# A change to a kernel

A Trainium2 kernel in Tile for eight cores. Each change is traced through the code before it is run; then its result is given, and at the end why.

## The inputs

From the reference program:

~~~python
D_MODEL = 1024
BATCH = 1
SEQ = 2048
DEPTH = 1
GLA_HEADS = 4
GLA_DK = 64
GLA_DV = 128
GLA_GATE_RANK = 16
GLA_GATE_TAU = 16.0
GLA_CHUNK = 64
GLA_QK = GLA_HEADS * GLA_DK
GLA_V = GLA_HEADS * GLA_DV
ATTN_HEADS = 8
ATTN_HEAD_DIM = 64
ATTN_DIM = ATTN_HEADS * ATTN_HEAD_DIM
DILATED_PAIRS = ((128, 1), (512, 4), (2048, 16))
ATTN_BLOCK = 128
MIX_WIDTH = GLA_V + ATTN_DIM
IN_SPLITS = (GLA_QK, GLA_QK, GLA_V, GLA_V, GLA_GATE_RANK, ATTN_DIM, ATTN_DIM, ATTN_DIM)
IN_WIDTH = sum(IN_SPLITS)
D_FF = 2816
CONV_WIDTH = 3
N_MOD = 6
EPS = 1e-6
kernel_name = "hybrid_gla_dilated_attn_convffn_block"
_drawn_inputs = setup_float32
def setup_float32(seed: int = 0) -> dict:
    key = jax.random.key(0)
    ks = jax.random.split(key, 17)
    f32 = jnp.float32
    L = DEPTH
    def nrm(k, shape, scale):
        return jax.random.normal(k, shape, f32) * scale
    return {
        "x": nrm(ks[0], (BATCH, SEQ, D_MODEL), 1.0),
        "c": nrm(ks[1], (BATCH, D_MODEL), 1.0),
        "w_ada": nrm(ks[2], (L, D_MODEL, N_MOD * D_MODEL), 0.5 * D_MODEL ** -0.5),
        "b_ada": nrm(ks[3], (L, N_MOD * D_MODEL), 0.02),
        "norm1_g": 1.0 + nrm(ks[4], (L, D_MODEL), 0.02),
        "w_in": nrm(ks[5], (L, D_MODEL, IN_WIDTH), D_MODEL ** -0.5),
        "gla_w_gate": nrm(ks[6], (L, GLA_GATE_RANK, GLA_QK), GLA_GATE_RANK ** -0.5),
        "gla_b_gate": nrm(ks[7], (L, GLA_QK), 0.02),
        "gla_norm_g": 1.0 + nrm(ks[8], (L, GLA_DV), 0.02),
        "q_norm_g": 1.0 + nrm(ks[9], (L, ATTN_HEAD_DIM), 0.02),
        "k_norm_g": 1.0 + nrm(ks[10], (L, ATTN_HEAD_DIM), 0.02),
        "w_out": nrm(ks[11], (L, MIX_WIDTH, D_MODEL), MIX_WIDTH ** -0.5),
        "norm2_g": 1.0 + nrm(ks[12], (L, D_MODEL), 0.02),
        "w_up": nrm(ks[13], (L, D_MODEL, 2 * D_FF), D_MODEL ** -0.5),
        "conv_w": nrm(ks[14], (L, CONV_WIDTH, 2 * D_FF), CONV_WIDTH ** -0.5),
        "conv_b": nrm(ks[15], (L, 2 * D_FF), 0.02),
        "w_down": nrm(ks[16], (L, D_FF, D_MODEL), D_FF ** -0.5),
    }
def setup_float32(seed=0):
    import zlib
    import numpy as np
    out = dict(_drawn_inputs(seed))
    spreads = {}
    factors = {'norm1_g': 8.0,
     'gla_b_gate': 8.0,
     'gla_norm_g': 8.0,
     'q_norm_g': 8.0,
     'k_norm_g': 8.0,
     'norm2_g': 8.0,
     'conv_b': 8.0}
    for name, (base, spread) in spreads.items():
        noise = np.random.default_rng([zlib.crc32(name.encode()), seed]).standard_normal(out[name].shape)
        drawn = base * np.exp(spread * noise) if base else spread * noise
        out[name] = __import__('jax').numpy.asarray(drawn.astype(out[name].dtype))
    for name, factor in factors.items():
        out[name] = (out[name] * factor).astype(out[name].dtype)
    return out
def setup_inputs():
    return {k: jnp.asarray(v).astype(jnp.bfloat16) for k, v in setup_float32(0).items()}
~~~

## The kernel

This version passes the check below. Parts that the changes do not touch are left out, as marked.

~~~python
import numpy as np
import ml_dtypes
import concourse.bass as bass
from concourse import mybir, dve_ops
from concourse.libnrt import PhysicalAddress, get_dma_mask_from_physical, logical_to_physical_core_id
BF = mybir.dt.bfloat16
F32 = mybir.dt.float32
ALU = mybir.AluOpType
ACT = mybir.ActivationFunctionType
AX = mybir.AxisListType
EPS = 1e-6
NEG = -1e30
ONE2 = float(np.uint32(0x3F803F80).view(np.float32))
GROUPS = [list(range(8))]
DIL = (1, 4, 16)
def input_shard_spec():
    a4 = ("core_a", "core_b")
    return {
        "gla_w_gate": (None, None, a4),
        "gla_b_gate": (None, a4),
    }
def _consts():
# ... lines 23 to 42 left out
    misc = np.zeros((128, 128 + 4 + 16 + 128 + 256), np.float32)
# ... lines 44 to 49 left out
    delta = np.zeros((16, 16), np.float32)
    delta[np.arange(16), np.arange(16)] = 1.0
# ... lines 52 to 54 left out
def kernel(tc, ins, outs):
# ... lines 56 to 69 left out
    LNEXP = "natural_log_exp_and_others"
    H = slice(64, 128)
    L = slice(0, 64)
    from contextlib import ExitStack
    top = ExitStack()
    with top:
# ... lines 76 to 78 left out
        XP = xtp.enter_context(tc.sbuf_pool(name="xtp", bufs=1, side="right"))
        EP = early.enter_context(tc.sbuf_pool(name="early", bufs=1, side="right"))
        man = ExitStack()
        ET = mybir.EngineType
        man.enter_context(tc.manual_schedule(engines={ET.PE, ET.Activation, ET.DVE, ET.Pool, ET.SP}))
        ps_stack = ExitStack()
        PS = ps_stack.enter_context(tc.psum_pool(name="ps1", bufs=8))
        def bank(dt=F32, shape=None):
            return PS.tile(shape or [128, 512], dt, name="bank")
        xw = keep.tile([128, 2, 1024], BF, name="xw")
        xh = keep.tile([4, 1024], BF, name="xh")
        svA = EP.tile([18, 128], BF, name="svA")
        svA2 = EP.tile([4, 128], BF, name="svA2")
        sv1 = EP.tile([128, 128], BF, name="sv1")
        sv2 = EP.tile([128, 128], BF, name="sv2")
        wglr = EP.tile([128, 8, 16], BF, name="wglr")
        wq = XP.tile([128, 8, 128], BF, name="wq")
        wk = XP.tile([128, 8, 128], BF, name="wk")
        wv = XP.tile([128, 8, 128], BF, name="wv")
        wadb = XP.tile([128, 8, 512], BF, name="wadb")
        wada = wadb[:, :, 0:256]
        misc = keep.tile([128, 532], BF, name="misc")
        ident = misc[:, 0:128]
        wgate = keep.tile([16, 256], BF, name="wgate")
        flag = keep.tile([128, 1], F32, name="flag")
        delta = keep.tile([16, 16], F32, name="delta")
        modT = keep.tile([128, 48], F32, name="modT")
        mod = modT[:]
        KP = ((0, 2), (2, 4), (4, 8))
        XTs = [XP.tile([128, 8, k1 - k0, 128], BF, name=f"XT{i}") for i, (k0, k1) in enumerate(KP)]
        XT1 = XP.tile([128, 8, 8, 128], BF, name="XT3")
        def xt(a, g, k):
            i = min(k // 2, 2)
            return XT1[:, 4 * g:4 * g + 4, k, :] if a else XTs[i][:, 4 * g:4 * g + 4, k - KP[i][0], :]
        GL = XP.tile([16, 8, 256], BF, name="GL")
        rs = keep.tile([128, 8, 260], BF, name="rs")
        xT = keep.tile([128, 8, 2, 130], BF, name="xT")
        def rows(t, r0, ap, n, eng):
            eng.dma_start(out=t[r0:r0 + n, :], in_=ap.rearrange("o (r f) -> (o r) f", f=128))
        w_ada = ins["w_ada"][0]
# ... lines 119 to 126 left out
        def load_qk(t, a0, g0):
            nc.sync.dma_start(out=t[:, :, 0:64], in_=w_in[:, bass.ds(pid * 64 + a0, 64)].rearrange(ra, p=128))
            nc.sync.dma_start(out=t[:, :, 64:128], in_=w_in[:, bass.ds(hh * 64 + g0, 64)].rearrange(ra, p=128))
# ... lines 130 to 136 left out
        epsb = keep.tile([128, 1], F32, name="epsb")
        nc.gpsimd.memset(epsb[:], EPS)
        ss = keep.tile([128, 3], F32, name="ss")
# ... lines 140 to 142 left out
        vec1 = keep.tile([128, 118], F32, name="vec1")
        vec2 = keep.tile([128, 94], F32, name="vec2")
        vecA = keep.tile([128, 14], F32, name="vecA")
        cond = keep.tile([128, 8], BF, name="cond")
        bias = keep.tile([128, 3], F32, name="bias")
        gq = keep.tile([128, 1], F32, name="gq")
        g1 = keep.tile([128, 8], F32, name="g1")
        sh1 = keep.tile([128, 8], BF, name="sh1")
        mod2 = keep.tile([128, 2], F32, name="mod2")
        mod4 = keep.tile([128, 4], F32, name="mod4")
        dg = EP.tile([128, 2, 128], BF, name="dg")
        ssb = keep.tile([128, 2], F32, name="ssb")
        send = keep.tile([128, 2, 8, 130], BF, name="send")
        yh = send[0:4, :, :, :].rearrange("p a b t -> p (a b t)")[:, 0:1024]
        yT = [EP.tile([128, 8, 128], BF, name=f"yT{a}") for a in range(2)]
        yTh = keep.tile([128, 8, 4], BF, name="yTh")
        glo = EP.tile([16, 256], BF, name="glo")
        ws = [XP.tile([128, 8, 128], BF, name=f"ws{i}") for i in range(3)]
# ... lines 161 to 163 left out
        PP = attn.enter_context(tc.sbuf_pool(name="pre", bufs=1, side="left", reuse_waits="tile"))
        masks = PP.tile([128, 2, 256], BF, name="masks")
        sel = PP.tile([128, 20, 128], BF, name="sel")
        zer = keep.tile([128, 1], BF, name="zer")
        qA = PP.tile([128, 2048], BF, name="qA")
        kA = PP.tile([128, 2048], BF, name="kA")
        hO = PP.tile([128, 8, 2, 130], BF, name="gsq")
        kV = PP.tile([128, 16, 4, 128], BF, name="kV")
        Sb = PP.tile([128, 16, 128], BF, name="Sb")
        wr = [PP.tile([128, 4, 512], BF, name=n) for n in ("Asb", "S")]
# ... lines 174 to 176 left out
        cc = coll.enter_context(tc.collective(replica_groups=GROUPS, shared_outs=[modT[:, 0:16], *(t[:] for t in XTs), XT1[:], GL[:]], sems=6))
# ... lines 178 to 184 left out
        csg = keep.tile([128, 8], F32, name="csg")
# ... lines 186 to 191 left out
        def diag(a):
            nc.vector.tensor_scalar(dg[:, a, :], ident, ss[:, a:a + 1], None, ALU.mult)
        def norm_t(a, banks):
            res = []
            for i in range(2):
                tp = banks[i][:].rearrange("p (k t) -> p k t", t=128)
                for k in range(4):
                    nc.tensor.matmul(tp[:, k, :], lhsT=xw[:, a, 512 * i + 128 * k:512 * i + 128 * k + 128], rhs=dg[:, a, :], start=k == 0, stop=k == 3)
                res.append(tp)
            return res
# ... lines 202 to 213 left out
        def late_rows():
            nc.gpsimd.dma_start(out=sv2[89:90, 0:64], in_=ins["q_norm_g"][:, :])
            nc.gpsimd.dma_start(out=sv2[93:94, :].rearrange("p (z f) -> p z f", z=2), in_=ins["gla_b_gate"][:, :].unsqueeze(1).to_broadcast([1, 2, 64]))
            nc.gpsimd.dma_start(out=sv2[90:91, 0:64], in_=ins["k_norm_g"][:, :])
            nc.gpsimd.dma_start(out=sv2[91:93, 64:128], in_=ins["gla_norm_g"].rearrange("o (r f) -> (o r) f", f=64))
        def gather(t, src, i):
            incx.append(cc.remote_dma_broadcast_einops(t[:].rearrange("p r k t -> p r (k t)"), src.rearrange("p k t -> p (k t)"), remote_sem=cc.sems[1 + i], repeat="R p f -> S p R f"))
        def evac(i):
            (nc.scalar.copy if i % 2 else nc.vector.tensor_copy)(yT[0][:, 2 * i:2 * i + 2, :], tp0[i // 2][:, 2 * (i % 2):2 * (i % 2) + 2, :])
# ... lines 223 to 238 left out
        def s4b(i, w):
            return s4[i][:].bitcast(BF).rearrange("p (k t) -> p k t", t=w)
        def pp_part(ks, kgs=(("k", 0), ("k", 1), ("q", 0), ("q", 1))):
            if True:
                for key, g in kgs:
                    for k in range(*ks):
                        nc.tensor.matmul(pproj[key, g][:], lhsT=(wks if key == "k" else wqs)[:, k, :], rhs=xt(0, g, k), start=k == 0, stop=k == 7)
        def raw_t(a):
            tp = s4b(3 - a, 128)
            for k in range(8):
                nc.tensor.transpose(tp[:, k, :], xw[:, a, 128 * k:128 * k + 128], ident)
        def raw_c(a):
            nc.scalar.copy(xT[:, :, a, 2:130], s4b(3 - a, 128))
        def raw_h():
            tp = s4b(3, 4)
            for k in range(8):
                nc.tensor.transpose(tp[:, k, :], xh[0:4, 128 * k:128 * k + 128], ident[0:4, 0:4])
            nc.scalar.copy(xT[:, :, :, 0:2], tp[:, 0:8, :].rearrange("p k (a t) -> p k a t", a=2))
# ... lines 257 to 263 left out
        cc.wait_inc(cc.sems[0], inc_m, acquire=[modT[:, 0:16]])
# ... lines 265 to 268 left out
        def scale_w(z):
            ks = slice(4 * z, 4 * z + 4)
            for i, w in ((0, wk), (1, wq)):
                nc.vector.tensor_tensor(ws[i][:, ks, :], w[:, ks, :], g1[:, ks].unsqueeze(2).to_broadcast([128, 4, 128]), ALU.mult)
                if z == 0 and i == 0:
                    diag(1)
        scale_w(0)
        def bias_qk():
            bp = pproj["q", 1]
            for i, w in enumerate((wk, wq)):
                for k in range(8):
                    nc.tensor.matmul(bp[:, i:i + 1], lhsT=w[:, k, :], rhs=sh1[:, k:k + 1], start=k == 0, stop=k == 7)
            nc.vector.tensor_copy(bias[:, 0:2], bp[:, 0:2])
        def own_h(a):
            for k in range(8):
                e = nc.gpsimd if (k + a) % 2 else nc.vector
                e.tensor_scalar(hO[:, k, a, 2:130], yT[a][:, k, :], g1[:, k:k + 1], mod[:, k:k + 1], ALU.mult, ALU.add)
        def vecs():
            tps = s4[3][:].bitcast(BF)
            nc.tensor.transpose(tps[:, 0:128], sv1[:, :], ident)
            nc.tensor.transpose(tps[:, 128:256], sv2[:, :], ident)
            nc.tensor.transpose(tps[:, 256:260], svA2[:, :], ident[0:4, 0:4])
            nc.vector.tensor_copy(vecA[:, 10:14], tps[:, 256:260])
            nc.vector.tensor_copy(vec1[:], tps[:, 0:118])
            nc.vector.tensor_copy(vec2[:], tps[:, 128:128 + 94])
            nc.vector.tensor_scalar(gq[:], vec2[:, 89:90], 0.125, None, ALU.mult)
# ... lines 295 to 314 left out
        def halo_a():
            nc.vector.scalar_tensor_tensor(yh, xh[:], 1.0 / 1024, xh[:], ALU.mult, ALU.mult, accum_out=ss[0:4, 2:3])
            nc.scalar.activation(ss[0:4, 2:3], ss[0:4, 2:3], ACT.Ln, bias=epsb[0:4, :])
            nc.scalar.activation(ss[0:4, 2:3], ss[0:4, 2:3], ACT.Exp, scale=-0.5)
            nc.vector.tensor_scalar(yh, xh[:], ss[0:4, 2:3], None, ALU.mult)
        def halo():
            tp = bank(BF, [128, 8, 4])
            for k in range(8):
                nc.tensor.transpose(tp[:, k, :], yh[0:4, 128 * k:128 * k + 128], ident[0:4, 0:4])
            nc.vector.tensor_copy(yTh[:], tp[:])
            nc.vector.tensor_tensor(yTh[:], yTh[:], g1[:].unsqueeze(2).to_broadcast([128, 8, 4]), ALU.mult)
            for a in range(2):
                nc.vector.tensor_tensor(hO[:, :, a, 0:2], yTh[:, :, 2 * a:2 * a + 2], mod[:, 0:8].unsqueeze(2).to_broadcast([128, 8, 2]), ALU.add)
        AP_ = attn.enter_context(tc.sbuf_pool(name="attn", bufs=1, side="left", reuse_waits="tile"))
        qraw = AP_.tile([128, 2048], F32, name="qraw")
        kraw = AP_.tile([128, 2048], F32, name="kraw")
        vcm = AP_.tile([128, 2048], BF, name="vcm")
        Gt = AP_.tile([128, 2, 2048], BF, name="G")
        G = Gt[:].rearrange("p a b -> p (a b)").bitcast(F32)
        T = AP_.tile([128, 2048], F32, name="T")
        qG = AP_.tile([128, 2048], BF, name="qG")
        kG = AP_.tile([128, 2048], BF, name="kG")
        VA = [AP_.tile([128, 16, 128 if i else 192], BF, name=f"VA{i}") for i in range(3)]
        VG = VA[0][:, :, 64:192]
        mx = AP_.tile([128, 48], F32, name="mx")
        mxb = AP_.tile([128, 48], BF, name="mxb")
        bst = AP_.tile([128, 9], F32, name="bst")
        fx = AP_.tile([128, 16, 15], F32, name="fx")
        fxh = AP_.tile([128, 8, 15], F32, name="fxh")
        fz = keep.tile([128, 16], F32, name="fz")
# ... lines 345 to 357 left out
        cc.wait_inc(cc.sems[4], incx[3], acquire=[XT1[:]])
# ... lines 359 to 375 left out
        ln8 = keep.tile([128, 1], F32, name="ln8")
        nc.gpsimd.memset(ln8[:], float(np.log(0.125)))
        ones = keep.tile([128, 128], BF, name="ones")
        nc.gpsimd.memset(ones[:], 1.0 / 1024)
        cc.wait_inc(cc.sems[5], inc_g, acquire=[GL[:]])
        coll.close()
        def mod_rest():
            gps = bank()
            for k in range(8):
                for m in range(4):
                    nc.tensor.matmul(gps[:, 4 * k + m:4 * k + m + 1], lhsT=wadb[:, k, 128 * m:128 * m + 128], rhs=cond[:, k:k + 1], start=True, stop=True)
            nc.vector.tensor_reduce(mod4[:], gps[:, 0:32].rearrange("p (k m) -> p m k", m=4), axis=AX.X, op=ALU.add)
            nc.vector.tensor_tensor(mod4[:], mod4[:], vecA[:, 10:14], ALU.add)
        def bias_v():
            bp = bank()
            for k in range(8):
                nc.tensor.matmul(bp[:, 0:1], lhsT=wv[:, k, :], rhs=sh1[:, k:k + 1], start=k == 0, stop=k == 7)
            nc.vector.tensor_copy(bias[:, 2:3], bp[:, 0:1])
            nc.gpsimd.tensor_tensor(ws[2][:], wv[:], g1[:].unsqueeze(2).to_broadcast([128, 8, 128]), ALU.mult)
        def r_proj(m):
            rp = bank()
            for k in range(8):
                nc.tensor.matmul(rp[:, 0:260], lhsT=wr[k // 4][:, k % 4, 128 * m:128 * m + 128], rhs=hO[:, k, :, :], start=k == 0, stop=k == 7)
            nc.scalar.activation(rs[64:128, 2 * m, :], rp[0:64, 0:260], ACT.Silu)
            nc.scalar.activation(rs[64:128, 2 * m + 1, :], rp[64:128, 0:260], ACT.Silu)
        early.close()
        def tokview(t, a, g):
            return t[:, 1024 * a + 512 * g:1024 * a + 512 * g + 512]
        def r4v(t):
            return t
        def proj(w, i, dst, a, g):
            if a == 0 and i < 2:
                pp = pproj["kq"[i], g]
            else:
                pp = bank()
                for k in range(8):
                    nc.tensor.matmul(pp[:], lhsT=w[:, k, :], rhs=xt(a, g, k), start=k == 0, stop=k == 7)
            if i == 2:
                nc.vector.tensor_scalar(tokview(dst[:], a, g), pp[:], bias[:, i:i + 1], None, ALU.add)
            else:
                nc.scalar.activation(tokview(dst[:], a, g), pp[:], ACT.Identity, bias=bias[:, i:i + 1])
        def proj_kq(a, g, which=(0, 1)):
            for w, i, dst, sq in [((wks, 0, kraw, kG), (wqs, 1, qraw, qG))[z] for z in which]:
                proj(w, i, dst, a, g)
                (nc.gpsimd if a or sq is qG else nc.vector).tensor_tensor(tokview(sq[L, :], a, g), tokview(dst[L, :], a, g), tokview(dst[L, :], a, g), ALU.mult)
        def norm(a, g):
            np_ = bank()
            nc.tensor.matmul(np_[:], lhsT=misc[0:64, 276:404], rhs=tokview(qG[L, :], a, g), start=True, stop=False)
            nc.tensor.matmul(np_[:], lhsT=misc[0:64, 404:532], rhs=tokview(kG[L, :], a, g), start=False, stop=True)
            nc.scalar.activation(np_[:], np_[:], ACT.Ln, bias=epsb[:])
            nc.scalar.activation(np_[:], np_[:], ACT.Exp, scale=-0.5)
            nc.vector.scalar_tensor_tensor(tokview(qA[L, :], a, g), tokview(qraw[L, :], a, g), gq[L, :], r4v(np_[L, :]), ALU.mult, ALU.mult)
            nc.vector.scalar_tensor_tensor(tokview(kA[L, :], a, g), tokview(kraw[L, :], a, g), vec2[L, 90:91], r4v(np_[H, :]), ALU.mult, ALU.mult)
        def gates(j):
            cs = slice(512 * j, 512 * j + 512)
            gp = bank()
            for a in range(2):
                nc.tensor.matmul(gp[:], lhsT=wgate[:, 128 * a:128 * a + 128], rhs=GL[:, 4 * j:4 * j + 4, 128 * a:128 * a + 128], start=a == 0, stop=a == 1)
            nc.scalar.activation(G[:, cs], gp[:], ACT.Abs, bias=vec2[:, 93:94])
            nc.vector.tensor_scalar(T[:, cs], gp[:], vec2[:, 93:94], 0.0, ALU.add, ALU.min)
        def gates_log(j):
            cs = slice(512 * j, 512 * j + 512)
            nc.scalar.activation(G[:, cs], G[:, cs], ACT.Exp, scale=-1.0)
            nc.scalar.activation(G[:, cs], G[:, cs], ACT.Ln, bias=1.0)
        def gates_scan(j):
            cs = slice(512 * j, 512 * j + 512)
            init = T[:, 512 * j - 1:512 * j] if j else 0.0
            nc.vector.tensor_tensor_scan(T[:, cs], T[:, cs], G[:, cs], init, ALU.add, ALU.subtract)
        mid = T[:, 15:1024:32]
        midg = mid.rearrange("p (c i) -> p c i", i=4)
        def gates_sub(j):
            cs = slice(512 * j, 512 * j + 512)
            nc.gpsimd.tensor_tensor(G[:, cs].rearrange("p (c t) -> p c t", t=32), T[:, cs].rearrange("p (c t) -> p c t", t=32),
                                    mid[:, 16 * j:16 * j + 16].unsqueeze(2).to_broadcast([128, 16, 32]), ALU.subtract)
        def gates_exp(a):
            cs = slice(1024 * a, 1024 * a + 1024)
            P = H if a else L
            nc.scalar.activation(kG[H, cs], G[P, 0:1024], ACT.Exp, scale=-1.0 / 16)
            nc.scalar.activation(qG[H, cs], G[P, 0:1024], ACT.Exp, scale=1.0 / 16, bias=ln8[P, :])
        def gates2():
            nc.gpsimd.memset(bst[:], 0.0)
            nc.gpsimd.tensor_copy(bst[:, 1:9], T[:, 127:1024:128])
            nc.gpsimd.tensor_tensor(fxh[:, :, 0:3], midg[:, :, 1:4], midg[:, :, 0:3], ALU.subtract)
            nc.gpsimd.tensor_tensor(fxh[:, :, 3:5], midg[:, :, 2:4], midg[:, :, 0:2], ALU.subtract)
            nc.gpsimd.tensor_tensor(fxh[:, :, 5:6], midg[:, :, 3:4], midg[:, :, 0:1], ALU.subtract)
            nc.gpsimd.tensor_tensor(fxh[:, :, 6:10], midg, bst[:, 0:8].unsqueeze(2).to_broadcast([128, 8, 4]), ALU.subtract)
            nc.gpsimd.tensor_tensor(fxh[:, :, 10:14], bst[:, 1:9].unsqueeze(2).to_broadcast([128, 8, 4]), midg, ALU.subtract)
            nc.gpsimd.memset(fz[H, :], 0.0)
            nc.gpsimd.tensor_tensor(fxh[:, :, 14:15], bst[:, 1:9].unsqueeze(2), bst[:, 0:8].unsqueeze(2), ALU.subtract)
            for a, P in ((0, L), (1, H)):
                nc.scalar.activation(fx[H, 8 * a:8 * a + 8, :], fxh[P, :, :], ACT.Exp, scale=1.0 / 16)
        def pass1(di, r, n):
            d = DIL[di]
            b = r * (16 // d) + n
            w = 256 if n else 128
            q0 = r + d * 128 * n
            k0 = r + d * 128 * max(n - 1, 0)
            sp = bank()
            nc.tensor.matmul(sp[:, 0:w], lhsT=qA[:, q0:q0 + 127 * d + 1:d], rhs=kA[:, k0:k0 + (w - 1) * d + 1:d], start=True, stop=True)
            p1max(di, b, sp, w)
        def p1max(di, b, sp, w):
            junk = AP_.tile([128, 256], BF, name="junk", bufs=2)
            nc.vector.custom_op(dve_ops.TENSOR_TENSOR_REDUCE_ADD_MAX, out=junk[:, 0:w], in0=sp[:, 0:w], in1=masks[:, 0, 256 - w:256],
                                s0=NEG, s1=1.0, accum_out=mx[:, 16 * di + b:16 * di + b + 1])
        p1q = [[(0, 0, n) for n in range(4 * j, 4 * j + 4)] + [(1, r, j) for r in range(4)] for j in range(4)]
        def p1b(r0):
            sp = bank()
            for r in range(r0, r0 + 4):
                nc.tensor.matmul(sp[:, 128 * (r - r0):128 * (r - r0) + 128], lhsT=qA[:, r:r + 2033:16], rhs=kA[:, r:r + 2033:16], start=True, stop=True)
            for r in range(r0, r0 + 4):
                p1max(2, r, sp[:, 128 * (r - r0):128 * (r - r0) + 128], 128)
        def p1(lst, n):
            for _ in range(n):
                if lst:
                    pass1(*lst.pop(0))
# ... lines 491 to 513 left out
        MIX = keep.tile([128, 2, 8, 130], BF, name="MIX")
        coll2 = ExitStack()
        cc = coll2.enter_context(tc.collective(replica_groups=GROUPS, shared_outs=[modT[:, 16:48], MIX[:]], sems=5))
        inc_m = cc.remote_dma_broadcast_einops(modT[:, 16:48].rearrange("p (r f) -> p r f", r=8), mod4[:], remote_sem=cc.sems[0], repeat="R p f -> S p R f")
        cc.wait_inc(cc.sems[0], inc_m, acquire=[modT[:, 16:48]])
# ... lines 519 to 528 left out
        FW = top.enter_context(tc.sbuf_pool(name="ffw", bufs=1, side="right", reuse_waits="tile"))
        wout = FW.tile([128, 8, 1024], BF, name="wout")
        nc.sync.dma_start(out=wout[0:64, :, :], in_=ins["w_out"][0][512:1024, :].rearrange("(k p) f -> p k f", p=64))
        nc.sync.dma_start(out=wout[64:128, :, :], in_=ins["w_out"][0][0:512, :].rearrange("(k p) f -> p k f", p=64))
        NU = 11
        g2b = FW.tile([128, 1024], F32, name="g2b")
        ups = []
        def load_up(u):
            t = FW.tile([128, 2, 8, 256], BF, name="wup", bufs=4)
            for z in range(2):
                nc.sync.dma_start(out=t[:, z, :, :], in_=w_up[:, 2816 * z + 256 * u:2816 * z + 256 * u + 256].rearrange(ra, p=128))
            ups.append(t)
# ... lines 541 to 544 left out
        def sub4(t):
            return t.rearrange("p (c i t) -> p c i t", c=16, i=4)
        def fxb(s):
            return fx[H, :, s:s + 4]
        def scaled(dst, src, s, eng):
            for c0 in range(0, 16, 8):
                eng.tensor_tensor(sub4(dst)[:, c0:c0 + 8], sub4(src)[:, c0:c0 + 8], fx[H, c0:c0 + 8, s:s + 4].unsqueeze(3).to_broadcast([64, 8, 4, 32]), ALU.mult)
        FI = {(1, 0): 0, (2, 1): 1, (3, 2): 2, (2, 0): 3, (3, 1): 4, (3, 0): 5}
# ... lines 553 to 561 left out
        kT = AP_.tile([128, 16, 64], BF, name="kT")
        S = PP.tile([128, 64, 16], F32, name="S")
        def g_kT(hf):
            ktp = bank(BF, [128, 8, 64])
            for j in range(8):
                c = 8 * hf + j
                nc.tensor.transpose(ktp[:, j, :], kE[H, 128 * c:128 * c + 128], ident[H, 64:128])
            nc.scalar.copy(kT[:, 8 * hf:8 * hf + 8, :], ktp[:])
        def g_kv(hf):
            kp = bank()
            cs = range(8 * hf, min(8 * hf + 8, 15))
            for c in cs:
                nc.tensor.matmul(kp[H, 64 * (c % 8):64 * (c % 8) + 64], lhsT=kT[:, c, :], rhs=VG[:, c, 64:128], start=True, stop=True)
            nc.scalar.copy(S[H, :, cs[0] + 1:cs[-1] + 2], kp[H, 0:64 * len(cs)].rearrange("p (c v) -> p v c", v=64))
        def vtr(di, hf):
            d = DIL[di]
            nb = 16 // d
            vt = bank(BF, [128, 8, 128])
            for j in range(8):
                b = 8 * hf + j
                r, n = b // nb, b % nb
                s0 = r + d * 128 * n
                nc.tensor.transpose(vt[:, j, :], vcm[:, s0:s0 + d * 127 + 1:d], ident)
            if di:
                nc.scalar.copy(VA[di][:, 8 * hf:8 * hf + 8, 0:64], vt[:, :, 0:64])
            else:
                nc.scalar.copy(VA[0][:, 8 * hf:8 * hf + 8, :].rearrange("p b (z e) -> p b z e", z=3)[:, :, 0:3:2, :], vt[:].rearrange("p b (z e) -> p b z e", z=2))
        r4 = AP_.tile([128, 16, 4], BF, name="r4")
        r16 = AP_.tile([128, 16, 16], BF, name="r16")
        tneg = AP_.tile([128, 16], F32, name="tneg")
        def merge16():
            nc.vector.tensor_copy(mxb[:, 32:48], mx[:, 32:48])
            nc.vector.tensor_tensor(r16[:], mxb[:, 32:48].unsqueeze(2).to_broadcast([128, 16, 16]), misc[:, 132:148].unsqueeze(1).to_broadcast([128, 16, 16]), ALU.mult)
            vtr(2, 0)
            vtr(2, 1)
            pm = bank()
            for r in range(16):
                nc.tensor.matmul(pm[:, 0:16], lhsT=sel[:, 4 + r, :], rhs=r16[:, r, :], start=r == 0, stop=r == 15)
            nc.vector.scalar_tensor_tensor(mneg[:], pm[:, 0:16], -1.0, tneg[:], ALU.mult, ALU.min)
        def merge4():
            nc.vector.tensor_copy(mxb[:, 16:32], mx[:, 16:32])
            nc.vector.tensor_tensor(r4[:], mxb[:, 16:32].unsqueeze(2).to_broadcast([128, 16, 4]), misc[:, 128:132].unsqueeze(1).to_broadcast([128, 16, 4]), ALU.mult)
        def gather4():
            pm = bank()
            for r in range(4):
                nc.tensor.matmul(pm[:, 0:16], lhsT=sel[:, r, :], rhs=r4[:, 4 * r:4 * r + 4, :], start=r == 0, stop=r == 3)
            nc.vector.tensor_tensor(tneg[:], pm[:, 0:16], mx[:, 0:16], ALU.max)
            nc.vector.tensor_scalar(tneg[:], tneg[:], -1.0, None, ALU.mult)
        mneg = AP_.tile([128, 16], BF, name="mneg")
        for m in range(4):
            p1(p1q[3], 2)
            r_proj(m)
            nc.vector.tensor_tensor(qG[H, 512 * m:512 * m + 512], qraw[H, 512 * m:512 * m + 512], qG[H, 512 * m:512 * m + 512], ALU.mult)
        scaled(qS[H, :], qG[H, :], 6, nc.gpsimd)
        g_kT(0)
# ... lines 617 to 624 left out
        p1b(8)
        vtr(1, 0)
        g_kv(0)
        p1b(12)
        vtr(1, 1)
        g_kv(1)
        merge16()
# ... lines 632 to 634 left out
        PA = ps2.enter_context(tc.psum_pool(name="ps2", bufs=2, reuse_waits="tile"))
        PC = ps2.enter_context(tc.psum_pool(name="psacc", bufs=1, reuse_waits="tile"))
        acc = [PC.tile([128, 512], F32, name=f"acc{i}") for i in range(4)]
        started = [False] * 4
        def gbank(dt=F32, shape=None):
            return PA.tile(shape or [128, 512], dt, name="gbank")
        Asb = PP.tile([128, 16, 128], BF, name="Asb")
        causal = misc[:, 148:276]
        def g_scan(i):
            nc.vector.tensor_tensor_scan(T[H, 512 * i:512 * i + 512], kraw[H, 1024 + 512 * i:1536 + 512 * i], S[H, 32 * i:32 * i + 32, :].rearrange("p v c -> p (v c)"), 0.0, ALU.mult, ALU.add)
            if i:
                nc.vector.tensor_copy(Sb[H, :, 64:128], T[H, 0:1024].rearrange("p (v c) -> p c v", c=16))
        def g_scores(b4):
            ap = gbank(F32, [128, 4, 128])
            for c4 in range(4):
                c = 4 * b4 + c4
                for I in range(4):
                    nc.tensor.matmul(ap[:, c4, 32 * I:32 * I + 32], lhsT=kV[:, c, I, :], rhs=qG[:, 128 * c + 32 * I:128 * c + 32 * I + 32], start=True, stop=True)
            nc.vector.tensor_tensor(Asb[:, 4 * b4:4 * b4 + 4, :], ap[:], causal.unsqueeze(1).to_broadcast([128, 4, 128]), ALU.mult)
        def g_out(b4):
            op = gbank(F32, [128, 4, 128])
            for c4 in range(4):
                c = 4 * b4 + c4
                nc.tensor.matmul(op[:, c4, :], lhsT=VG[:, c, :], rhs=Asb[:, c, :], start=c4 == 0, stop=False)
            for c4 in range(4):
                c = 4 * b4 + c4
                nc.tensor.matmul(op[:, c4, :], lhsT=Sb[:, c, :], rhs=qS[:, 128 * c:128 * c + 128], start=False, stop=c4 == 3)
            nc.vector.tensor_copy(send[H, b4 // 2, 4 * (b4 % 2):4 * (b4 % 2) + 4, 2:130], op[H, :, :])
        def send_half(P, a, sem):
            if a == 0:
                nc.gpsimd.memset(send[P, 0, 0, 0:2], 0.0)
            else:
                nc.gpsimd.tensor_copy(send[P, 1, 0, 0:2], send[P, 0, 7, 128:130])
            nc.gpsimd.tensor_copy(send[P, a, 1:8, 0:2], send[P, a, 0:7, 128:130])
            inc = cc.remote_dma_broadcast_einops(MIX[P, a, :, :], send[P, a, :, :], remote_sem=cc.sems[sem], rearrange="R p S f -> S p R f")
            cc.wait_inc(cc.sems[sem], inc, acquire=[MIX[P, a, :, :]])
        mtS = AP_.tile([16, 128], BF, name="mtS")
        mt = PA.tile([16, 128], BF, name="sbank")
        nc.tensor.transpose(mt[:], mneg[:], ident)
        nc.vector.tensor_copy(mtS[:], mt[:])
        nc.sync.dma_start(out=qA[84:85, 1024:2048], in_=mtS[8:16, :])
        for c0 in range(0, 8, 4):
            nc.vector.tensor_tensor(qA[64:80, 128 * c0:128 * c0 + 512].rearrange("p (c t) -> p c t", t=128), mtS[:].unsqueeze(1).to_broadcast([16, 4, 128]),
                                    delta[:, c0:c0 + 4].unsqueeze(2).to_broadcast([16, 4, 128]), ALU.mult)
        gsq = PP.tile([128, 8, 2, 130], BF, name="gsq")
        grs = qraw[:, 0:1040].rearrange("p (a h t) -> p a h t", a=2, h=4)
        grb = kraw[:].bitcast(BF)[:, 0:1040].rearrange("p (a h t) -> p a h t", a=2, h=4)
        onesg = keep.tile([128, 64], BF, name="onesg")
        nc.gpsimd.memset(onesg[:], 1.0 / 128)
        def g_rs():
            for z in range(2):
                nc.vector.tensor_scalar(rs[H, z:8:2, :], rs[H, z:8:2, :], vec2[H, 91 + z:92 + z], None, ALU.mult)
        def g_own_a(a):
            nc.vector.tensor_tensor(gsq[H, :, a, :], MIX[H, a, :, :], MIX[H, a, :, :], ALU.mult)
        def g_own_r(a):
            nc.vector.tensor_tensor(MIX[H, a, :, :], MIX[H, a, :, :], rs[H, :, 130 * a:130 * a + 130], ALU.mult)
        def g_own_b(a):
            for h0 in range(0, 4, 2):
                gp = gbank()
                for hd in range(h0, h0 + 2):
                    for z in range(2):
                        nc.tensor.matmul(gp[H, 130 * (hd - h0):130 * (hd - h0) + 130], lhsT=onesg[H, :], rhs=gsq[H, 2 * hd + z, a, :], start=z == 0, stop=z == 1)
                nc.scalar.activation(grs[H, a, h0:h0 + 2, :].rearrange("p h t -> p (h t)"), gp[H, 0:260], ACT.Ln, bias=epsb[H, :])
        def g_own_c(a):
            nc.scalar.activation(grb[H, a, :, :], grs[H, a, :, :], ACT.Exp, scale=-0.5)
            for z in range(2):
                nc.vector.tensor_tensor(MIX[H, a, z:8:2, :], MIX[H, a, z:8:2, :], grb[H, a, :, :], ALU.mult)
        def finish(bk):
            lr = AP_.tile([128, 512], F32, name="lr", bufs=2)
            nc.scalar.activation(lr[H, :], acc[bk][H, :], ACT.Ln)
            nc.scalar.activation(lr[L, :], lr[H, :], ACT.Exp, scale=-1.0)
            nc.vector.tensor_tensor(send[L, bk // 2, 4 * (bk % 2):4 * (bk % 2) + 4, 2:130], acc[bk][L, :].rearrange("p (s t) -> p s t", s=4),
                                    lr[L, :].rearrange("p (s t) -> p s t", s=4), ALU.mult)
            if bk == 1:
                send_half(L, 0, 3)
        def pack(blocks):
            cur, tot, res = [], 0, []
            for di, r, n, u0, u1 in blocks:
                w = 128 * (u1 - u0)
                if tot + w > 512:
                    res.append(cur)
                    cur, tot = [], 0
                cur.append((di, r, n, u0, u1, tot))
                tot += w
            res.append(cur)
            return res
        groups = (pack([(0, 0, n, 0, 2) for n in range(7)] + [(0, 0, 7, 0, 1)]) + pack([(2, r, 0, 0, 1) for r in range(16)])
                  + pack([(1, r, n, 0, 2 if n < 3 else 1) for n in range(4) for r in range(4)])
                  + pack([(0, 0, 7, 1, 2), (0, 0, 15, 0, 1)] + [(0, 0, n, 0, 2) for n in range(8, 15)]))
        def qk(bl, name):
            sp = PA.tile([128, 512], F32, name=name)
            i = 0
            while i < len(bl):
                di, _, _, u0, u1, o = bl[i]
                j = i
                while j < len(bl) and bl[j][3:5] == (u0, u1):
                    j += 1
                w = 128 * (u1 - u0)
                nc.tensor.matmul(sp[:, o:o + w * (j - i)], lhsT=ident, rhs=masks[:, 1, 128 * u0:128 * u1].unsqueeze(1).to_broadcast([128, j - i, w]), start=i == 0, stop=False)
                i = j
            for i, (di, r, n, u0, u1, o) in enumerate(bl):
                d = DIL[di]
                k0 = r + d * 128 * n
                q0 = k0 + d * 128 * u0
                w = 128 * (u1 - u0)
                nc.tensor.matmul(sp[:, o:o + w], lhsT=kA[:, k0:k0 + 127 * d + 1:d], rhs=qA[:, q0:q0 + (w - 1) * d + 1:d], start=False, stop=i == len(bl) - 1)
            tot = o + w
            pt = AP_.tile([128, 512], BF, name="pt", bufs=5)
            nc.scalar.activation(pt[:, 0:tot], sp[:, 0:tot], ACT.Exp)
            return pt
        def pv(bl, pt):
            for di, r, n, u0, u1, o in bl:
                vt = VA[di][:, r * (16 // DIL[di]) + n, 0:128]
                if di == 2:
                    for bk in range(4):
                        nc.tensor.matmul(acc[bk][:, r:r + 16 * 31 + 1:16], lhsT=vt, rhs=pt[:, o + 32 * bk:o + 32 * bk + 32], start=r == 0 and bk >= 2, stop=False)
                    continue
                for u in range(u0, u1):
                    p = pt[:, o + 128 * (u - u0):o + 128 * (u - u0) + 128]
                    if di == 1:
                        nc.tensor.matmul(acc[n + u][:, r:r + 4 * 127 + 1:4], lhsT=vt, rhs=p, start=False, stop=u == 0 and r == 3 and n < 2)
                    else:
                        bk, c0 = (n + u) // 4, 128 * ((n + u) % 4)
                        nc.tensor.matmul(acc[bk][:, c0:c0 + 128], lhsT=vt, rhs=p, start=(n, u) in ((0, 0), (3, 1)), stop=(n, u) in ((11, 0), (14, 1)))
                if di == 1 and r == 3 and n < 2:
                    finish(n)
                if di == 0 and n in (11, 14):
                    finish(2 + (n == 14))
        side = {0: lambda: (g_scan(0),),
                1: lambda: (g_scores(1),),
                2: lambda: (g_scan(1),),
                3: lambda: (g_scores(2),),
                4: lambda: (g_rs(),),
                5: lambda: (g_scores(3),),
                6: lambda: (g_out(0),),
                7: lambda: (g_out(1), send_half(H, 0, 1),),
                8: lambda: (g_out(2),),
                9: lambda: (g_out(3), send_half(H, 1, 2),),
                10: lambda: ((g_own_a(0), g_own_r(0)),),
                11: lambda: (g_own_b(0),),
                12: lambda: ((g_own_a(1), g_own_r(1)),),
                13: lambda: (g_own_c(0),),
                15: lambda: (g_own_b(1),),
                16: lambda: (g_own_c(1),)}
        g_scores(0)
        late = []
        for i, bl in enumerate(groups):
            late.append((bl, qk(bl, "sbank")))
            if len(late) > 2:
                pv(*late.pop(0))
            if i in side:
                side[i]()
        for args in late:
            pv(*args)
        send_half(L, 1, 4)
# ... lines 790 to 792 left out
        FP = top.enter_context(tc.sbuf_pool(name="ffn", bufs=1, side="right", reuse_waits="tile"))
        P3 = top.enter_context(tc.psum_pool(name="ps3", bufs=1, reuse_waits="tile"))
        wd = FP.tile([128, 22, 1024], BF, name="wd")
        def load_wd(z):
            nc.sync.dma_start(out=wd[:, 2 * z:2 * z + 2, :], in_=ins["w_down"][0][256 * z:256 * z + 256, :].rearrange(ra, p=128))
# ... lines 798 to 802 left out
        g2_d = nc.dram_tensor("g2_rows", [8, 128], F32)
        nc.sync.dma_start(out=g2_d[:, :].rearrange("m p -> p m"), in_=mod[:, 40:48])
        nc.sync.dma_start(out=g2b[:], in_=g2_d[:, :].rearrange("m p -> (m p)").unsqueeze(0).to_broadcast([128, 1024]))
        def bank3():
            return P3.tile([128, 512], F32, name="b3", bufs=4)
        x1b = FP.tile([128, 8, 2, 130], BF, name="x1b")
        x1q = FP.tile([128, 8, 2, 130], BF, name="x1q")
        x1r = FP.tile([128, 8, 2, 130], BF, name="x1r")
        g2n = FP.tile([128, 8], F32, name="g2n")
        nc.vector.scalar_tensor_tensor(g2n[:], mod[:, 32:40], 1.0, vec1[:, 16:24], ALU.add, ALU.mult)
        halo_g = FP.tile([128, 8], F32, name="halo_g")
        halo_s = FP.tile([128, 8], F32, name="halo_s")
        nc.gpsimd.tensor_tensor(halo_g[:], g2n[:], flag[:].to_broadcast([128, 8]), ALU.mult)
        nc.gpsimd.tensor_tensor(halo_s[:], mod[:, 24:32], flag[:].to_broadcast([128, 8]), ALU.mult)
        rs2 = FP.tile([128, 2, 130], F32, name="rs2")
        rsb = FP.tile([128, 2, 130], BF, name="rsb")
        h2 = FP.tile([128, 8, 2, 130], BF, name="h2")
        def w_out_half(a, hooks={}):
            for m in range(8):
                hooks.get(m, lambda: None)()
                wp = bank3()
                for k in range(8):
                    nc.tensor.matmul(wp[:, 0:130], lhsT=wout[:, k, 128 * m:128 * m + 128], rhs=MIX[:, a, k, :], start=k == 0, stop=k == 7)
                nc.vector.scalar_tensor_tensor(x1b[:, m, a, :], wp[:, 0:130], mod[:, 16 + m:17 + m], xT[:, m, a, :], ALU.mult, ALU.add)
                if m % 2:
                    nc.scalar.activation(x1q[:, m - 1:m + 1, a, :], x1b[:, m - 1:m + 1, a, :], ACT.Square)
        def norm2_mm(a):
            s2 = bank3()
            for m in range(8):
                nc.tensor.matmul(s2[:, 0:130], lhsT=ones[:], rhs=x1q[:, m, a, :], start=m == 0, stop=m == 7)
            nc.scalar.activation(rs2[:, a, :], s2[:, 0:130], ACT.Ln, bias=epsb[:])
            nc.scalar.activation(rsb[:, a, :], rs2[:, a, :], ACT.Exp, scale=-0.5)
        def norm2(a, m0, acts):
            ms = slice(m0, m0 + 4)
            nc.vector.tensor_tensor(x1r[:, ms, a, :], x1b[:, ms, a, :], rsb[:, a, :].unsqueeze(1).to_broadcast([128, 4, 130]), ALU.mult)
            c0 = 0 if a else 2
            for m in range(m0, m0 + 4):
                if m in acts:
                    nc.scalar.activation(h2[:, m, a, c0:130], x1r[:, m, a, c0:130], ACT.Identity, bias=mod[:, 24 + m:25 + m], scale=g2n[:, m:m + 1])
                else:
                    nc.vector.tensor_scalar(h2[:, m, a, c0:130], x1r[:, m, a, c0:130], g2n[:, m:m + 1], mod[:, 24 + m:25 + m], ALU.mult, ALU.add)
            if a == 0:
                nc.vector.tensor_tensor(h2[:, ms, 0, 0:2], x1r[:, ms, 0, 0:2], halo_g[:, ms].unsqueeze(2).to_broadcast([128, 4, 2]), ALU.mult)
                nc.vector.tensor_tensor(h2[:, ms, 0, 0:2], h2[:, ms, 0, 0:2], halo_s[:, ms].unsqueeze(2).to_broadcast([128, 4, 2]), ALU.add)
        w_out_half(0)
        w_out_half(1, {1: lambda: norm2_mm(0), 3: lambda: norm2(0, 0, (1, 3)), 5: lambda: norm2(0, 4, (5, 7))})
        up0 = [bank3() for _ in range(3)] + [P3.tile([128, 512], F32, name="dn", bufs=3) for _ in range(3)]
        def up_half(i, a):
            for k in range(8):
                nc.tensor.matmul(up0[i][:, 130 * a:130 * a + 130], lhsT=ups[i // 4][:, i % 2, k, 128 * (i % 4 // 2):128 * (i % 4 // 2) + 128], rhs=h2[:, k, a, :], start=k == 0, stop=k == 7)
        up_half(0, 0)
        norm2_mm(1)
# ... lines 855 to 861 left out
        x1t = FP.tile([128, 2, 1024], BF, name="x1t")
        def x1_rows(a):
            xt_ = P3.tile([128, 8, 128], BF, name="b3", bufs=4)
            for m in range(8):
                nc.tensor.transpose(xt_[:, m, :], x1b[:, m, a, 2:130], ident)
            nc.vector.tensor_copy(x1t[:, a, :], xt_[:].rearrange("p m t -> p (m t)"))
        act = FP.tile([128, 22, 256], BF, name="act")
        def w0(m): return vec1[:, 74 + m:75 + m]
        def w1(m): return vec2[:, m:m + 1]
        def w2(m): return vec2[:, 44 + m:45 + m]
        def cb(m): return vec1[:, 30 + m:31 + m]
        def gate(j, cv):
            sg = FP.tile([128, 2, 128], BF, name="sg", bufs=4)
            nc.scalar.activation(sg[:], cv[0][:], ACT.Silu)
            nc.gpsimd.tensor_tensor(act[:, j, :].rearrange("p (a t) -> p a t", a=2), sg[:], cv[1][:], ALU.mult)
        prev = None
        for u in range(NU):
            if u in (6, 9):
                x1_rows(u // 9)
            for jj in range(2):
                j = 2 * u + jj
                cv, t0s, uu = [], [], []
                for z in range(2):
# ... lines 885 to 892 left out
                    t0 = FP.tile([128, 2, 128], BF, name="t0", bufs=4)
                    t1 = FP.tile([128, 2, 128], BF, name="t1", bufs=4)
                    t2 = FP.tile([128, 2, 128], BF, name="t2", bufs=4)
# ... lines 896 to 910 left out
        with tc.collective(replica_groups=GROUPS, shared_outs=[u[:] for u in ups[7:]], sems=len(pieces)) as cc:
            for i, (a, c0, cw, og) in enumerate(pieces):
                dp = P3.tile([128, 512], F32, name="dn", bufs=3)
                for k in range(22):
                    nc.tensor.matmul(dp[:, 0:cw], lhsT=act[:, k, 128 * a:128 * a + 128], rhs=wd[:, k, c0:c0 + cw], start=k == 0, stop=k == 21)
                o1 = FP.tile([128, 512], F32, name="o1", bufs=2)
                ob = FP.tile([128, 512], BF, name="ob", bufs=4)
                nc.vector.tensor_tensor(o1[:, 0:cw], dp[:, 0:cw], g2b[:, c0:c0 + cw], ALU.mult)
                nc.vector.tensor_tensor(ob[:, 0:cw], o1[:, 0:cw], x1t[:, a, c0:c0 + cw], ALU.add)
                for arm in tc.SwitchCoreId([ET.Pool], n=512):
# ... lines 921 to 926 left out
                    if me == 0:
                        cc.wait_inc(cc.sems[i], 8 * len(mine), acquire=[og])
                nc.sync.dma_start(out=outv[a][:, :, c0:c0 + cw], in_=og)
        man.close()
~~~

## The check

Each version is built for the chip and then run in the instruction-level simulator with its race detector on. The run must end, and the outputs must be finite and agree with the reference within bounds. A version can fail by a data race, a semaphore race, a deadlock, NaN or inf, wrong values, a read of memory that it has not written, or a refusal by the build. The simulator fills memory that was never written with NaN and refuses most reads of bytes that still belong to an earlier tile. Tile gives a tile its slot at its first write; tiles of one tag take their slots in the order in which the code first writes them, while other ready work may be reordered; a deadlock over slots is found when the kernel is built. The race detector takes semaphore waits and drains, with what follows from them, as order. Queue order serves between TensorE's matmuls and transposes, except in the row-tile case below; on another engine it does not order a compute instruction's write after an earlier compute instruction's read, whatever the distance. It also counts as data races, when nothing orders them, two engines on one PSUM bank and 32-partition quadrant, reads included; two matmuls from different row tiles of one tiling mode into one bank and quadrant; and two Pool instructions in which different Q7 cores both read or both write the same 16 partitions, the cores being counted from each operand's start partition. A wait on an engine's compute instruction covers its earlier compute instructions. Most reads of SBUF or PSUM bytes last written under another tensor's name are refused, padding included.

## Change 1, to the kernel above

~~~diff
--- before.py
+++ after.py
@@ -589,9 +589,11 @@
         r4 = AP_.tile([128, 16, 4], BF, name="r4")
         r16 = AP_.tile([128, 16, 16], BF, name="r16")
         tneg = AP_.tile([128, 16], F32, name="tneg")
+        def spread16(r0, r1):
+            nc.vector.tensor_copy(mxb[:, 32 + r0:32 + r1], mx[:, 32 + r0:32 + r1])
+            nc.vector.tensor_tensor(r16[:, r0:r1, :], mxb[:, 32 + r0:32 + r1].unsqueeze(2).to_broadcast([128, r1 - r0, 16]), misc[:, 132:148].unsqueeze(1).to_broadcast([128, r1 - r0, 16]), ALU.mult)
         def merge16():
-            nc.vector.tensor_copy(mxb[:, 32:48], mx[:, 32:48])
-            nc.vector.tensor_tensor(r16[:], mxb[:, 32:48].unsqueeze(2).to_broadcast([128, 16, 16]), misc[:, 132:148].unsqueeze(1).to_broadcast([128, 16, 16]), ALU.mult)
+            spread16(12, 16)
             vtr(2, 0)
             vtr(2, 1)
             pm = bank()
@@ -625,6 +627,7 @@
         p1b(8)
         vtr(1, 0)
         g_kv(0)
+        spread16(0, 12)
         p1b(12)
         vtr(1, 1)
         g_kv(1)
@@ -644,13 +647,18 @@
             nc.vector.tensor_tensor_scan(T[H, 512 * i:512 * i + 512], kraw[H, 1024 + 512 * i:1536 + 512 * i], S[H, 32 * i:32 * i + 32, :].rearrange("p v c -> p (v c)"), 0.0, ALU.mult, ALU.add)
             if i:
                 nc.vector.tensor_copy(Sb[H, :, 64:128], T[H, 0:1024].rearrange("p (v c) -> p c v", c=16))
-        def g_scores(b4):
-            ap = gbank(F32, [128, 4, 128])
+        scb = {}
+        def g_scores_mm(b4):
+            ap = scb[b4] = gbank(F32, [128, 4, 128])
             for c4 in range(4):
                 c = 4 * b4 + c4
                 for I in range(4):
                     nc.tensor.matmul(ap[:, c4, 32 * I:32 * I + 32], lhsT=kV[:, c, I, :], rhs=qG[:, 128 * c + 32 * I:128 * c + 32 * I + 32], start=True, stop=True)
-            nc.vector.tensor_tensor(Asb[:, 4 * b4:4 * b4 + 4, :], ap[:], causal.unsqueeze(1).to_broadcast([128, 4, 128]), ALU.mult)
+        def g_scores_mask(b4):
+            nc.vector.tensor_tensor(Asb[:, 4 * b4:4 * b4 + 4, :], scb[b4][:], causal.unsqueeze(1).to_broadcast([128, 4, 128]), ALU.mult)
+        def g_scores(b4):
+            g_scores_mm(b4)
+            g_scores_mask(b4)
         def g_out(b4):
             op = gbank(F32, [128, 4, 128])
             for c4 in range(4):
@@ -670,12 +678,14 @@
             cc.wait_inc(cc.sems[sem], inc, acquire=[MIX[P, a, :, :]])
         mtS = AP_.tile([16, 128], BF, name="mtS")
         mt = PA.tile([16, 128], BF, name="sbank")
+        g_scores_mm(0)
         nc.tensor.transpose(mt[:], mneg[:], ident)
+        g_scores_mm(1)
         nc.vector.tensor_copy(mtS[:], mt[:])
         nc.sync.dma_start(out=qA[84:85, 1024:2048], in_=mtS[8:16, :])
-        for c0 in range(0, 8, 4):
-            nc.vector.tensor_tensor(qA[64:80, 128 * c0:128 * c0 + 512].rearrange("p (c t) -> p c t", t=128), mtS[:].unsqueeze(1).to_broadcast([16, 4, 128]),
-                                    delta[:, c0:c0 + 4].unsqueeze(2).to_broadcast([16, 4, 128]), ALU.mult)
+        for c0, c1 in ((0, 3), (3, 8)):
+            nc.vector.tensor_tensor(qA[64:80, 128 * c0:128 * c1].rearrange("p (c t) -> p c t", t=128), mtS[:].unsqueeze(1).to_broadcast([16, c1 - c0, 128]),
+                                    delta[:, c0:c1].unsqueeze(2).to_broadcast([16, c1 - c0, 128]), ALU.mult)
         gsq = PP.tile([128, 8, 2, 130], BF, name="gsq")
         grs = qraw[:, 0:1040].rearrange("p (a h t) -> p a h t", a=2, h=4)
         grb = kraw[:].bitcast(BF)[:, 0:1040].rearrange("p (a h t) -> p a h t", a=2, h=4)
@@ -701,8 +711,7 @@
                 nc.vector.tensor_tensor(MIX[H, a, z:8:2, :], MIX[H, a, z:8:2, :], grb[H, a, :, :], ALU.mult)
         def finish(bk):
             lr = AP_.tile([128, 512], F32, name="lr", bufs=2)
-            nc.scalar.activation(lr[H, :], acc[bk][H, :], ACT.Ln)
-            nc.scalar.activation(lr[L, :], lr[H, :], ACT.Exp, scale=-1.0)
+            nc.gpsimd.tensor_scalar(lr[L, :], acc[bk][H, :], -1.0, None, ALU.pow)
             nc.vector.tensor_tensor(send[L, bk // 2, 4 * (bk % 2):4 * (bk % 2) + 4, 2:130], acc[bk][L, :].rearrange("p (s t) -> p s t", s=4),
                                     lr[L, :].rearrange("p (s t) -> p s t", s=4), ALU.mult)
             if bk == 1:
@@ -761,7 +770,7 @@
                 if di == 0 and n in (11, 14):
                     finish(2 + (n == 14))
         side = {0: lambda: (g_scan(0),),
-                1: lambda: (g_scores(1),),
+                1: lambda: (g_scores_mask(1),),
                 2: lambda: (g_scan(1),),
                 3: lambda: (g_scores(2),),
                 4: lambda: (g_rs(),),
@@ -776,7 +785,7 @@
                 13: lambda: (g_own_c(0),),
                 15: lambda: (g_own_b(1),),
                 16: lambda: (g_own_c(1),)}
-        g_scores(0)
+        g_scores_mask(0)
         late = []
         for i, bl in enumerate(groups):
             late.append((bl, qk(bl, "sbank")))
~~~

### Trace

1. The hunks, in order.
- (a) `spread16(r0, r1)` is new. It writes `mxb[:, 32+r0:32+r1]` and `r16[:, r0:r1, :]`, and `merge16` now calls `spread16(12, 16)`.
- (b) `spread16(0, 12)` is called between `g_kv(0)` and `p1b(12)`.
- (c) `g_scores` is split into `g_scores_mm` (TensorE into tag `gbank`) and `g_scores_mask` (VectorE into `Asb`), with the tile held in `scb`.
- (d) `g_scores_mm(0)` comes before the `mt` transpose and `g_scores_mm(1)` after it.
- (e) The `qA[64:80, ...]` fill is cut at 3 instead of 4.
- (f) In `finish`, two ScalarE activations become one `nc.gpsimd.tensor_scalar(lr[L, :], acc[bk][H, :], -1.0, None, ALU.pow)`.
- (g) `side[1]` and the call before the loop now run only the masks.

2. Hunk (a), coverage. `spread16(0, 12)` writes `mxb` columns 32 to 43 and `r16` rows 0 to 11. `spread16(12, 16)` writes columns 44 to 47 and rows 12 to 15. Together these are the former 32:48 and all 16 rows. The broadcasts have shape `[128, 12, 16]` and `[128, 4, 16]` on both inputs, and the outputs match. The `merge16` matmul loop reads `r16[:, r, :]` for r = 0..15, and each row has been written under that name.

3. Hunk (b): are `mx` columns 32 to 43 written before the early copy? `p1b(r0)` calls `p1max(2, r, ...)`, which writes `mx` column 32 + r for r0 to r0+3. `p1b(8)` stands just above and gives columns 40 to 43. The calls for r0 = 0 and 4 are not among the printed lines. They belong before `p1b(8)`, in the omitted lines 617 to 624 or earlier, so the printed lines do not settle them. `p1b(12)` gives columns 44 to 47, and it comes before `merge16`. The writer and reader are both VectorE, and the semaphores are generated from the tile accesses. No printed line contradicts the order.

4. Hunk (c), operands. The mask still reads one PSUM operand, `scb[b4][:]`, and one SBUF operand, `causal`, and writes `Asb[:, 4*b4:4*b4+4, :]`. VectorE may take one PSUM tensor input. The tile is stored at creation and first written by its own matmuls, so `scb[0]` and `scb[1]` cannot be swapped. `g_scores(2)` and `g_scores(3)` go through the wrapper, with the same two instructions in the same order.

5. Hunk (d): can the `gbank` slots deadlock? `PA` has bufs=2, so tags `gbank` and `sbank` take 4 banks, and `acc0` to `acc3` take 4 more: 8 in all. The `gbank` sequence is scores 0 (slot 0), scores 1 (slot 1), scores 2 (needs slot 0), scores 3 (needs slot 1), then the `g_out` and `g_own_b` tiles.
- Slot 0 is freed by `g_scores_mask(0)`, which is issued before the group loop and depends only on the matmuls of scores 0.
- Slot 1 is freed by `g_scores_mask(1)` at i = 1, before `g_scores(2)` at i = 3.
- Neither mask waits for a later `gbank` tile. On VectorE, mask 0 follows the `mtS` copy and the `qA` products, which need the transpose of `mneg`. The transpose sits between the two matmul batches on TensorE, with no wait on a `gbank` release. No cycle appears.

6. Hunk (d), data. Scores 0 and 1 read `kV[:, 0..7, I, :]` and `qG[:, 0:1024]`. The printed writer of the high half of `qG` is the `for m in range(4)` loop, which precedes this point. The other writers are in the left-out lines, and so is the fill of `kV`. `g_scores(0)` previously stood only a few lines lower, after `gsq`, `onesg` and function definitions. None of the printed lines crossed by the move writes `kV` or `qG`; the `qA` lines write a different tile.

7. Hunk (e). Products with (c0, c1) = (0, 3) cover `qA` columns 0 to 383, and (3, 8) covers 384 to 1023. The old pair covered 0 to 511 and 512 to 1023, so the union is the same. The shapes are `[16, 3, 128]` and `[16, 5, 128]`. Both inputs, `mtS` and `delta`, start at partition 0, so the two SBUF inputs share a quadrant. Complete and legal.

8. Hunk (f), dataflow. The old code wrote `lr[H]` and then `lr[L]`; the multiply reads only `lr[L]`. The new instruction writes all 512 columns of `lr[L]` as x to the power -1, so in value it replaces exp(-ln x). No later line reads `lr[H]`, so leaving those partitions unwritten harms nothing.

9. Hunk (f), legality: may that engine read this operand? `acc = [PC.tile([128, 512], F32, name=f"acc{i}") ...]`, with `PC = ps2.enter_context(tc.psum_pool(name="psacc", ...))`, so `acc[bk][H, :]` lies in PSUM. The instruction is named explicitly on `nc.gpsimd`, not on `nc.any`, so no routing moves it elsewhere. The Trainium skill's PSUM page says that GpSimd has no PSUM port at all, neither read nor write, and that any GpSimd op with a PSUM operand fails the back end's verifier with "GPSIMD Instructions cannot access PSUM".
Does some other Pool instruction in the kernel show otherwise? The printed `nc.gpsimd` calls take SBUF tiles, for example `G` and `T` in `gates_sub`, `fxh`, `bst` and `midg` in `gates2`, `ws[2]` and `wv`, `send` in `send_half`, and `sg` and `cv` in `gate`. In `own_h`, which alternates engines, the source is `yT`, an SBUF tile. No printed Pool line has a PSUM operand.
`finish` is called for banks 0 and 1 (`di == 1 and r == 3 and n < 2`) and for 2 and 3 (`finish(2 + (n == 14))`), so the illegal instruction is emitted four times on every build. This is a fault that no schedule avoids.

10. Hunk (f), what would follow. Bank ordering against TensorE and the partition shift from 64 to 0 would matter only if the instruction could exist. No run is reached.

11. Hunk (g). `g_scores_mask(0)` before the loop and `g_scores_mask(1)` at i = 1 each run once. `g_out(0)` at i = 6 reads `Asb` rows 0 to 3 and `g_out(1)` at i = 7 reads rows 4 to 7, both written earlier. Sound.

12. Weighing. The splits of `spread16`, of the score matmuls and of the `qA` fill hold on the printed lines, with the early `p1b` calls unseen. The PSUM operand on the Pool engine in `finish` is certain and is met while building, before any simulation, race check or comparison. The forecast is that the build refuses the kernel at `nc.gpsimd.tensor_scalar(lr[L, :], acc[bk][H, :], ...)`.

Verdict before the run: the build refuses it (chance of passing: 2 in 100).

### Result

The version was refused by the build.

~~~text
AssertionError: tensor_scalar on nc.gpsimd: op0=pow and op1=bypass must each be one of bypass, add, subtract, mult, max, min, is_equal, is_gt, is_ge, is_le, is_lt, the Pool engine's TENSOR_SCALAR op set (neuron-cc: NCC_IXCG966 "Instruction engine check failed (Pool)"; a bit-vector op pair is a Vector-engine-only form there, NCC_IBIR766). not_equal and the bit-vector ops run on nc.vector.tensor_scalar; divide, pow, mod and abs_max on neither engine's tensor_scalar
~~~

## Trying a fix

The assertion names the operation pair: `op0=pow` with `op1=bypass` (the `None`) is outside the Pool engine's `TENSOR_SCALAR` set. It comes from the line that the change put into `finish`, `nc.gpsimd.tensor_scalar(lr[L, :], acc[bk][H, :], -1.0, None, ALU.pow)`. Step 9 named the right line but another reason, the PSUM operand; the message speaks of the operation only. Both bar this line. Moving it to `nc.vector` unchanged would not do, because the message says that pow runs on neither engine's `tensor_scalar`. The repair must supply 1/x without pow, on an engine that reads PSUM, in one instruction and off ScalarE as the change intended. VectorE's reciprocal does this. No other printed line uses `ALU.pow`.

~~~diff
--- before.py
+++ after.py
@@ -712,5 +712,5 @@
         def finish(bk):
             lr = AP_.tile([128, 512], F32, name="lr", bufs=2)
-            nc.gpsimd.tensor_scalar(lr[L, :], acc[bk][H, :], -1.0, None, ALU.pow)
+            nc.vector.reciprocal(lr[L, :], acc[bk][H, :])
             nc.vector.tensor_tensor(send[L, bk // 2, 4 * (bk % 2):4 * (bk % 2) + 4, 2:130], acc[bk][L, :].rearrange("p (s t) -> p s t", s=4),
                                     lr[L, :].rearrange("p (s t) -> p s t", s=4), ALU.mult)
~~~

The reciprocal has one PSUM input and an fp32 SBUF output, so both refusals of the old line are gone. The multiply that follows still has one PSUM and one SBUF input. The shift from partition 64 to 0 resembles the read of `np_[H, :]` in `norm`. Tile orders the two VectorE instructions through `lr`. The remaining risks are the unseen `p1b(0)` and `p1b(4)` calls before `spread16(0, 12)` and the unseen writers of `kV`. A pass is likely. Chance of passing: 88 in 100.

The patched version passed the check.

The pass confirms that the build accepts VectorE's reciprocal of the PSUM operand and that the values stay in bounds; the patched version was not run on a chip. The patch cures the fault and adds no wait beyond the data's own. It gives up only the use of Pool: the work moves to VectorE, and the ScalarE pair stays removed. The other hunks passed together, not one by one.

## Why change 1 failed

The deciding rule is the Pool engine's list of operations for `tensor_scalar`, which the message gives. The Trainium skill's PSUM page adds a second bar, which no run tested alone. Before the change, ScalarE, which reads PSUM, formed the reciprocal as Ln and then Exp with scale -1.0, so neither rule was touched.

On a chip. The build refuses this version, so no program exists and nothing reaches a chip.

The trace in hindsight. The outcome was right, but by another rule on the right instruction: step 9 decided it on the PSUM operand, and no step tested whether the operation is allowed.

Step 9, "emitted four times on every build": false; the build stops at the refused call, so no build emits four. Step 6, "The printed writer of the high half of `qG` is the `for m in range(4)` loop": false; `gates_exp` also prints a write of `qG[H, cs]`. Its next clause, "The other writers are in the left-out lines", fails with it, since `proj_kq` prints a write of the low half as well. Step 6, "only a few lines lower": false; roughly a hundred printed lines.

Step 5, "depends only on the matmuls of scores 0": too narrow; `Asb` takes the slot of the `wr` tile of the same name, so its first write also waits for the reads in `r_proj`. That adds no cycle.

Step 3 rested on left-out `p1b` calls and step 6 on the left-out fill of `kV`. The patched version keeps `spread16`, the score split and the 3/8 cut, and it passed, so the check bears out both as they stand in this kernel, though the lines remain unseen.

To carry over. When an elementwise instruction is moved to `nc.gpsimd`, check both its ALU ops against the set that the Pool engine allows for that instruction (for `tensor_scalar`, the set in the message) and the memory of every operand, since one line can break both rules and the build names only one.
